# A change to a kernel

A Trainium2 kernel in raw Bass. Each change is traced through the code before it is run; then its result is given, and at the end why.

## The inputs

From the reference program:

~~~python
D_MODEL = 1024
BATCH = 1
SEQ = 256
DEPTH = 2
N_MIXERS = 2
N_MLSTM = (DEPTH + 1) // 2
N_HGRN = DEPTH // 2
CHUNK = 64
M_HEADS = 8
M_DV = D_MODEL // M_HEADS
M_DQK = M_DV // 2
M_QK = M_HEADS * M_DQK
M_V = M_HEADS * M_DV
M_PROJ = 2 * M_QK + 2 * M_V + 2 * M_HEADS
CONV_K = 4
IGATE_CAP = 15.0
HG_EXPAND = 128
HG_HEADS = D_MODEL // HG_EXPAND
HG_DK = HG_EXPAND
HG_DV = D_MODEL // HG_HEADS
HG_PROJ = 2 * HG_HEADS * HG_DK + 2 * D_MODEL
D_FF = 2816
N_EXPERTS = 8
TOP_K = 2
D_FF_EXPERT = D_FF // 2
EPS = 1e-6
NEG = -1e30
F_FLOOR = 1e-30
DEPTH_2 = 1
MEM_LEN = 256
MOBA_HEADS = 8
MOBA_HEAD_DIM = 64
MOBA_BLOCK = 256
MOBA_TOPK = 3
FOX_HEADS = 8
FOX_HEAD_DIM = 64
MEM_HEADS = 4
MEM_HEAD_DIM = 128
Q_BLOCK = 128
ROPE_THETA = 500000.0
ROPE_FRACTION_DIV = 4
N_BRANCHES = 3
D_FF_2 = ((-((-8 * D_MODEL) // 3)) + 255) // 256 * 256
NORM_EPS = 1e-6
MOBA_WIDTH = MOBA_HEADS * MOBA_HEAD_DIM
FOX_WIDTH = FOX_HEADS * FOX_HEAD_DIM
MEM_WIDTH = MEM_HEADS * MEM_HEAD_DIM
def setup_inputs(seed=0):
    out = dict(first_inputs(seed))
    for name, value in second_inputs(seed + 1).items():
        if name != "x":
            out[name + "_2"] = value
    return out
def setup_inputs(seed=0):
    import zlib
    import numpy as np
    out = dict(_drawn_inputs(seed))
    spreads = {}
    factors = {'norm1_w': 3.685,
     'norm2_w': 2.859,
     'm_i_bias': 8.0,
     'm_conv_b': 8.0,
     'm_norm_w': 6.537,
     'h_norm_w': 4.588,
     'g_q_moba_2': 4.199,
     'g_k_moba_2': 5.651,
     'g_q_fox_2': 4.697,
     'g_k_fox_2': 4.615,
     'g_q_mem_2': 8.0,
     'g_k_mem_2': 8.0,
     'g_mem_2': 5.847,
     'b_forget_2': 32.272}
    for name, (base, spread) in spreads.items():
        noise = np.random.default_rng([zlib.crc32(name.encode()), seed]).standard_normal(out[name].shape)
        drawn = base * np.exp(spread * noise) if base else spread * noise
        out[name] = jnp.asarray(drawn.astype(out[name].dtype))
    for name, factor in factors.items():
        out[name] = (out[name] * factor).astype(out[name].dtype)
    return out
~~~

## The kernel

This version passes the check below. Parts that the changes do not touch are left out, as marked.

~~~python
from contextlib import ExitStack
import numpy as np
import concourse.bass as bass
from concourse import mybir
SEQ, D = 256, 1024
KT = D // 128
TT = SEQ // 128
M_HEADS, M_DQK, M_DV = 8, 64, 128
M_QK, M_V = M_HEADS * M_DQK, M_HEADS * M_DV
H_HEADS, H_D = 8, 128
D_FF, N_EXPERTS = 2816, 8
D_GROUP = D_FF // 2
FT = D_GROUP // 128
# ... lines 14 to 20 left out
UNIT = 2048
# ... lines 22 to 25 left out
C_ID, C_CAUSAL, C_CAUSALT, C_COS, C_SIN, C_FOX, C_RANK, C_LEVEL = 0, 128, 256, 384, 400, 416, 434, 448
C_COLS = C_LEVEL + (LEVELS + 1) * 128
BRANCHES = ((0, A_HEADS, A_D, True, False), (A_HEADS, A_HEADS, A_D, True, True),
            (2 * A_HEADS, C_HEADS, C_D, False, False))
NORMED = ((0, 0, A_D, 0, 0, 0), (1, A_D, A_D, 0, 1, 1), (None, 4 * A_D + C_D, C_D, 2, 1, 2),
          (3, 2 * A_D, A_D, 1, 0, 3), (4, 3 * A_D, A_D, 1, 1, 4), (6, 4 * A_D, C_D, 2, 0, 6))
NORM_BEHIND = {entry[5]: n for n, entry in enumerate(NORMED)}
PAIR_HEADS = 2 + 2 + 1 + 2 + 2 + 1 + 2 + 1
PAIR_FFN = PAIR_HEADS + 2 + 2 + 2 + 2
# ... lines 35 to 40 stand in the diff
N_HEADS = len(HEAD_OF)
OUT_OF = tuple(4 * b + (h * BRANCHES[b][2]) // 128 for b, h in HEAD_OF)
OUT_LAST = {max(g for g in range(N_HEADS) if OUT_OF[g] == n): n for n in range(12)}
def gate_units(b):
# ... lines 45 to 47 left out
ATT_UNITS = (gate_units(0) + gate_units(1) + gate_units(2)
# ... lines 49 to 80 left out
def shape_constants():
    c = np.zeros((128, C_COLS), np.float32)
    c[:, C_ID:C_ID + 128] = np.eye(128)
    row, col = np.arange(128)[:, None], np.arange(128)[None, :]
# ... lines 85 to 105 left out
def build(nc, t, out):
    fp, fr, bf, i32 = mybir.dt.float32, mybir.dt.float32r, mybir.dt.bfloat16, mybir.dt.int32
    ALU, ACT, AX = mybir.AluOpType, mybir.ActivationFunctionType, mybir.AxisListType
    ctx = ExitStack()
    with ctx:
        ctx.enter_context(nc.allow_non_contiguous_dma(reason="small parameters"))
        def sb(name, shape, dt=fp):
            return ctx.enter_context(nc.sbuf_tensor(name, shape, dt))
# ... lines 114 to 119 left out
        AH = sb("AH", [128, KT, SEQ], fr)
        AL = sb("AL", [128, KT, SEQ], fr)
        HH = sb("HH", [128, 12, SEQ], fr)
        HL = sb("HL", [128, 12, SEQ], fr)
# ... lines 124 to 126 left out
        ones = sb("ones", [128, SEQ])
        identb = sb("identb", [128, 128], bf)
        maskb = sb("maskb", [128, 2, 128], bf)
        vec = sb("vec", [128, 128])
        adab = sb("adab", [128, 96])
        mod = sb("mod", [128, 4, KT])
# ... lines 133 to 139 stand in the diff
            TS = plain.enter_context(nc.sbuf_tensor("TS", [128, TT, D], fp))
            Z = plain.enter_context(nc.sbuf_tensor("Z", [128, 10240], fp))
        t_high = sb("t_high", [128, TT, D], fr)
        t_low = sb("t_low", [128, TT, D], fr)
        sb("z_front", [128, 5120])
        z_back = sb("z_back", [128, 5120], fr)
        ident = cst[:, C_ID:C_ID + 128]
        ps = ctx.enter_context(nc.psum_tensor("ps", [128, 8, 512], fp))
# ... lines 148 to 152 left out
        gates = col[:, 96:112].rearrange("p (i e) -> p i e", i=TT)
        gcur = col[:, 112:114]
        bias8 = col[:, 114:118]
        lbc = col[:, 120:136]
        lgt = col[:, 136:152].rearrange("p (i e) -> p i e", i=TT)
        oh = col[:, 152:184].rearrange("p (w i e) -> p w i e", w=2, i=TT)
        lg2 = col[:, 184:200].rearrange("p (i e) -> p i e", i=TT)
        io8 = col[:, 200:208]
# ... lines 161 to 168 stand in the diff
        w_used = sem("w_used")
        ada_used = sem("ada_used")
        ada_sum, gate_in = sem("ada_sum"), sem("gate_in")
        ps_free = sem("ps_free")
# ... lines 173 to 175 left out
        vec_step, act_step = sem("vec_step"), sem("act_step")
# ... lines 177 to 195 left out
        pick_set, place_tp, place_set = sem("pick_set"), sem("place_tp"), sem("place_set")
        e_gather, e_high, e_in = sem("e_gather"), sem("e_high"), sem("e_in")
        e_silu, e_prod, e_tp, e_hidden = sem("e_silu"), sem("e_prod"), sem("e_tp"), sem("e_hidden")
        e_set, e_low, e_back = sem("e_set"), sem("e_low"), sem("e_back")
        e_hh, t_split, t_back = sem("e_hh"), sem("t_split"), sem("t_back")
# ... lines 201 to 222 left out
        Y = tok(Z[:, 0:2048])
# ... lines 224 to 227 left out
        e_hid = acc[:, 1, :].rearrange("p (b j n) -> p b j n", b=2, j=TT)
        e_out_h, e_out_l = tok(z_back[:, 0:2048]), tok(z_back[:, 2048:4096])
        chosen, place = tok(z_back[:, 4096:4608]), tok(z_back[:, 4608:5120])
        numbers = Z[:, 4096:4352]
# ... lines 232 to 270 left out
            def next_pair(self):
                p, b = self.pair, self.pb
                self.pair, self.pb = p + 1, (b + 1) % 4
                return p, 2 * b
            def after_groups(self, n, pairs=8):
                w = Walk()
                w.slot, w.hl, w.pb, w.ada, w.depth = self.slot, self.hl, self.pb, self.ada, self.depth
                w.uses = [c + n * (18 // self.depth) for c in self.uses]
                w.unit, w.pair = self.unit + n * 18, self.pair + n * pairs
                w.hidden = self.hidden + (n * 6 if pairs == 8 else 0)
                w.free_at = {(w.slot + k) % w.depth: (w_lo, w.unit - w.depth + k + 1) for k in range(w.depth)}
                return w
        COLS = [(256 * c, min(256, D_GROUP - 256 * c)) for c in range(6)]
        KS = [(4 * g, min(4, FT - 4 * g)) for g in range(3)]
        JOBS = [KT * COLS[j // 2][1] for j in range(12)] + [512 * KS[j % 3][1] for j in range(6)]
        E_COLS = [(512 * c, min(512, D_GROUP - 512 * c)) for c in range(3)]
        E_JOBS = [4 * E_COLS[j // 4][1] for j in range(12)] + JOBS[12:]
        LEAD = 2
# ... lines 289 to 306 left out
            def m_unit(w, wm, k0, nk, c0, n=512):
                slot = load(w, wm[:, k0:k0 + nk, c0:c0 + n], nk * n, lambda r: r.rearrange("p (k n) -> p k n", k=nk))
                u, _ = w.next_unit()
                w.free_at[slot] = (w_lo, u + 1)
# ... lines 311 to 407 left out
        def _(act):
            steps = [0]
            def link(ins):
                steps[0] += 1
                ins.then_inc(act_step, 1)
                act.wait_ge(act_step, steps[0])
# ... lines 414 to 425 left out
            act.activation(cond[:, :], vec[:, V_C:V_C + 8], ACT.Silu).then_inc(cond_set, 1)
            act.dma_start(cst[:, C_ID + 128:], t["shape_consts"][:, C_ID + 128:]).then_inc(cst_in, 16)
            def hi(w, n=UNIT):
                s, full = w.next_raw()
                u, h = w.next_unit()
                act.wait_ge(raw_full[s], full)
                at_least(act, w_used, u - N_HL + 1)
                act.activation(whi[:, h, 0:n], raw_at[s][:, 0:n], ACT.Copy).then_inc(w_hi, 1)
# ... lines 434 to 440 left out
            def root(n, c0=0):
                roots[0] += 1
                act.wait_ge(root_in, roots[0])
                act.activation(rs[:, c0:c0 + n], rs[:, c0:c0 + n], ACT.Sqrt).then_inc(root_out, 1)
# ... lines 445 to 471 left out
            def group(w, side=lambda j: None, begin=0):
                first_unit, first_pb, done = w.unit - begin, w.pb, w.hidden
                def silu(c):
                    act.wait_ge(w_used, first_unit + 2 * c + 2)
                    at_least(act, hid_done, done + c - 1)
                    n, bank = 2 * COLS[c][1], 2 * ((first_pb + c) % 4)
                    act.activation(sil[:, c % 2, 0:n], ps[:, bank, 0:n], ACT.Silu).then_inc(silu_done, 1)
                for j in range(begin, 18):
# ... lines 480 to 482 left out
                    if 3 <= j <= 13 and j % 2:
                        silu((j - 3) // 2)
                w.hidden = done + 6
                for _ in range(8):
# ... lines 487 to 494 stand in the diff
                       .then_inc(e_high, 1)
            def expert(v, e, tiles):
                first = v.unit - LEAD
                banks = [2 * ((v.pb + i) % 4) for i in range(E_PAIRS)]
                def silu(c):
                    act.wait_ge(w_used, first + 4 * c + 2)
                    n = E_COLS[c][1]
                    act.activation(e_hid[:, c % 2, 0:tiles, 0:n], ps[:, banks[(1, 3, 6)[c]]:banks[(1, 3, 6)[c]] + tiles, 0:n],
                                   ACT.Silu).then_inc(e_silu, 1)
                def output(c):
                    act.wait_ge(w_used, first + 12 + 3 * (c + 1))
                    bank = banks[12 + 2 * c]
                    act.activation(e_out_h[:, 0:tiles, 512 * c:512 * c + 512], ps[:, bank:bank + tiles, :],
                                   ACT.Copy).then_inc(e_set, 1)
                def hidden_high(c):
                    act.wait_ge(e_tp, 3 * e + c + 1)
                    nb = E_COLS[c][1] // 128
                    act.activation(HH[:, 4 * c:4 * c + nb, 0:128 * tiles], features_of(banks[(5, 8, 11)[c]], nb, tiles),
                                   ACT.Copy).then_inc(e_hh, 1)
                for j in range(LEAD, 18 + LEAD):
                    hi(v, E_JOBS[j % 18])
                    if j == 3:
                        act.wait_ge(place_tp, e + 1)
                        act.activation(place[:, 0:tiles, :].rearrange("p j t -> p (j t)"), ps[:, banks[0], 0:SEQ * tiles],
                                       ACT.Copy).then_inc(place_set, 1)
# ... lines 520 to 525 left out
                    if j == 14:
                        v.pb = (v.pb + 9) % 4
                        expert_input(v, 2 * e + 2, tiles)
                        hidden_high(2)
                    if j == 17:
# ... lines 531 to 536 stand in the diff
            act.wait_ge(cleared, 2)
            act.dma_start(bias8[0:8, 0:1], t["m_i_bias"].rearrange("o h -> h o")).then_inc(small_in, 16)
            act.dma_start(bias8[32:40, 1:2], t["m_f_bias"].rearrange("o h -> h o")).then_inc(small_in, 16)
            act.dma_start(bias8[0:8, 3:4], t["b_forget_2"].rearrange("o h -> h o")).then_inc(small_in, 16)
            act.dma_start(bias8[32:40, 3:4], t["b_forget_2"].rearrange("o h -> h o")).then_inc(small_in, 16)
# ... lines 542 to 573 left out
            for q in range(2):
                act.wait_ge(conv_done, q + 1)
                act.activation(qk[:, 4 * q:4 * q + 4, :], qk[:, 4 * q:4 * q + 4, :], ACT.Silu).then_inc(qk_silu, 1)
                take(M_BEFORE[9 + 2 * q:11 + 2 * q])
            def values_out(c):
                act.wait_ge(w_used, 6 + 2 * c)
# ... lines 580 to 585 left out
                act.sem_inc(ps_free, 1)
# ... lines 587 to 589 left out
            def output_gate(c):
                act.wait_ge(w_used, 10 + 2 * c)
                act.activation(og[:, :, 512 * c:512 * c + 512], ps[:, 6:8, :], ACT.Tanh, scale=0.5).then_inc(ogs_set, 1)
                act.wait_ge(ogs_set, c + 1)
                act.sem_inc(ps_free, 1)
# ... lines 595 to 660 left out
            act.activation(og, og, ACT.Silu).then_inc(ogs_set, 1)
# ... lines 662 to 686 left out
            act.activation(mm2[:, 3, :], mm2[:, 2, :], ACT.Exp).then_inc(g_act, 1)
# ... lines 688 to 690 left out
            expert_input(w, 0, TT)
            w.pair = PAIR_MOE
            def experts(tiles):
                with act.Fori(0, N_EXPERTS) as e:
                    expert(w.after_groups(e, E_PAIRS), e, tiles)
# ... lines 696 to 702 stand in the diff
            squares(memx)
            second_half(vec[:, V_GMEM:V_GMEM + 8])
            his(w, 2)
            act.wait_ge(a_ready, 2 * 7)
# ... lines 707 to 726 left out
            def exponential(gh):
                _, _, dh, causal, _ = BRANCHES[HEAD_OF[gh][0]]
# ... lines 729 to 737 left out
            def gate(u):
                _, b, c, _ = ATT_UNITS[u]
                act.wait_ge(w_used, first_unit + u + 1)
# ... lines 741 to 743 left out
                act.sem_inc(ps_free, 1)
# ... lines 745 to 763 left out
        def _(pe):
            w = Walk()
            stage = [0]
            def pair(w):
                p, bank = w.next_pair()
                at_least(pe, ps_free, p - 3)
                return bank
            def three(o, sh, sl, mh, ml, first, last):
                pe.matmul(o, sh, mh, start=first, stop=False)
                pe.matmul(o, sh, ml, start=False, stop=False)
                return pe.matmul(o, sl, mh, start=False, stop=last)
# ... lines 775 to 779 left out
            def t_unit(w, bank, n=256):
                u, h = w.next_unit()
                pe.wait_ge(w_lo, u + 1)
                wh = whi[:, h, 0:KT * n].rearrange("p (k n) -> p k n", k=KT)
                wl = wlo[:, h, 0:KT * n].rearrange("p (k n) -> p k n", k=KT)
                for f in range(n // 128):
                    for k in range(KT):
                        if k % 4 == 0:
                            input_half(k // 4)
# ... lines 789 to 795 stand in the diff
                pe.wait_ge(w_lo, u + 1)
                wh = whi[:, h, 0:nk * n].rearrange("p (k n) -> p k n", k=nk)
                wl = wlo[:, h, 0:nk * n].rearrange("p (k n) -> p k n", k=nk)
# ... lines 799 to 806 stand in the diff
                for _ in range(chunks):
                    bank = pair(w)
                    for k0 in range(0, kts, 4):
                        m_unit(w, bank, k0, 4, kts, sh, sl, s0)
# ... lines 811 to 850 left out
            def group(w):
# ... lines 852 to 856 left out
                for c in range(2):
                    bank = pair(w)
                    for k0, nk in KS:
                        if c == 0:
# ... lines 861 to 868 stand in the diff
                        cut = slice(512 * q + 128 * k, 512 * q + 128 * (k + 1))
                        for i in range(TT):
                            pe.matmul(o, t_high[:, i, cut], chosen[:, i, 0:128 * tiles], start=i == 0, stop=False)
                            ins = pe.matmul(o, t_low[:, i, cut], chosen[:, i, 0:128 * tiles], start=False, stop=i == TT - 1)
                    ins.then_inc(e_gather, 1)
            def expert(w, e, tiles):
                def hidden_tp(bank, c):
                    pe.wait_ge(e_prod, 3 * e + c + 1)
                    for b in range(E_COLS[c][1] // 128):
                        for j in range(tiles):
                            c0 = SEQ * (b % 2) + 128 * j
                            ins = pe.transpose(ps[:, bank + b // 2, c0:c0 + 128],
                                               e_hid[:, c % 2, j, 128 * b:128 * (b + 1)], ident)
                    ins.then_inc(e_tp, 1)
# ... lines 883 to 887 left out
                ins.then_inc(place_tp, 1)
                for c, (_, n) in enumerate(E_COLS):
                    for first in (True, False):
                        bank = pair(w)
                        for k0 in (0, 4):
                            if c == 0 and first:
                                pe.wait_ge(e_in, 2 * e + k0 // 4 + 1)
# ... lines 895 to 897 left out
                pe.wait_ge(pick_set, e + 2)
                gather(w, tiles)
                tp_bank = pair(w)
                def put_back(bank, c):
                    pe.wait_ge(e_low, 2 * e + c + 1)
                    for i in range(TT):
                        for j in range(tiles):
                            at_ = place[:, j, 128 * i:128 * (i + 1)]
                            pe.matmul(ps[:, bank + i, :], at_, e_out_h[:, j, 512 * c:512 * c + 512], start=j == 0, stop=False)
                            ins = pe.matmul(ps[:, bank + i, :], at_, e_out_l[:, j, 512 * c:512 * c + 512],
                                            start=False, stop=j == tiles - 1)
                    ins.then_inc(e_back, 1)
                bank = pair(w)
                for k0, nk in KS:
                    pe.wait_ge(e_hidden, 3 * e + 1 + k0 // 4)
                    m_unit(w, bank, k0, nk, FT, HH, HL, tiles=tiles)
                    if k0 == 0:
                        hidden_tp(tp_bank, 2)
                back_bank, bank = pair(w), pair(w)
                for k0, nk in KS:
                    if k0 == KS[-1][0]:
                        pe.wait_ge(place_set, e + 1)
# ... lines 920 to 925 stand in the diff
            pe.transpose(ps[:, bank, 0:128], TS[:, 1, 0:128], ident)
            pe.transpose(ps[:, bank + 1, 0:96], TS[0:96, 1, 128:256], cst[0:96, C_ID:C_ID + 96]).then_inc(rows_t, 1)
            ada_bank = pair(w)
            transposes(w)
# ... lines 930 to 979 left out
            def m_gate_half(n):
                c, k0, i = n // 4, 4 * (n // 2 % 2), n % 2
                if i == 0:
                    if k0 == 0:
                        p, _ = w.next_pair()
                        if c:
                            pe.wait_ge(ps_free, p)
# ... lines 987 to 990 left out
                wh = whi[:, h_, :].rearrange("p (k n) -> p k n", k=4)
                wl = wlo[:, h_, :].rearrange("p (k n) -> p k n", k=4)
                for k in range(4):
                    kk = k0 + k
# ... lines 995 to 1002 left out
            for slot in range(M_HEADS + 1):
# ... lines 1004 to 1009 left out
                if slot == M_HEADS - 1:
                    p, _ = w.next_pair()
# ... lines 1012 to 1072 left out
            for i in range(TT):
                bank = pair(w)
                if i == 0:
                    pe.wait_ge(ps_free, w.pair - 1)
# ... lines 1077 to 1112 left out
            pe.wait_ge(pick_set, 1)
            gather(w, TT)
            assert w.pair == PAIR_MOE
            keep_busy(w, 11)
            def experts(tiles):
                with pe.Fori(0, N_EXPERTS) as e:
                    expert(w.after_groups(e, E_PAIRS), e, tiles)
# ... lines 1120 to 1126 stand in the diff
            new_input()
            m_matrix(w, 2)
            stage[0] += 1
            transposes(w)
# ... lines 1131 to 1154 left out
            pe.wait_ge(ps_free, w.pair)
            def scores(gh):
                b, h = HEAD_OF[gh]
                _, _, dh, causal, fox = BRANCHES[b]
# ... lines 1159 to 1185 left out
            def head_values(gh):
                b, h = HEAD_OF[gh]
                _, _, dh, causal, _ = BRANCHES[b]
# ... lines 1189 to 1201 left out
            def stream_half(u, i):
                kind, b, c, k0 = ATT_UNITS[u]
                if i == 0:
                    if kind == "b":
                        pe.wait_ge(t_y, 4 * b + 4)
                    if k0 == 0:
                        p, _ = w.next_pair()
                        pe.wait_ge(ps_free, p if u < ATT_INSIDE else p - 2)
                    n, unit_at[u] = w.next_unit()
                    pe.wait_ge(w_lo, n + 1)
                wh = whi[:, unit_at[u], :].rearrange("p (k n) -> p k n", k=4)
                wl = wlo[:, unit_at[u], :].rearrange("p (k n) -> p k n", k=4)
                sh, sl, s0, kts = (AH, AL, k0, KT) if kind == "g" else (HH, HL, 4 * b, 4)
# ... lines 1215 to 1218 left out
                if i == 1:
                    ins.then_inc(w_used, 1)
# ... lines 1221 to 1234 left out
            pe.wait_ge(ps_free, w.pair)
# ... lines 1236 to 1250 left out
            new_input(whole=True)
            assert w.pair == PAIR_FFN2 and w.pb == PAIR_FFN2 % 4
            with pe.Fori(0, 2) as e:
                group(w.after_groups(e))
# ... lines 1255 to 1260 stand in the diff
                dve.wait_ge(vec_step, steps[0])
            def both(ins, s, n):
                ins.then_inc(s, 1)
                dve.wait_ge(s, n)
            def free(w, ins):
                w.next_pair()
                ins.then_inc(ps_free, 1)
                dve.wait_ge(ps_free, w.pair)
            def bank_of(w):
                return 2 * w.pb
            def lo(w, n=UNIT):
                s, _ = w.next_raw()
                u, h = w.next_unit()
                dve.wait_ge(w_hi, u + 1)
                dve.tensor_tensor(wlo[:, h, 0:n], raw_at[s][:, 0:n], whi[:, h, 0:n].bitcast(fp), ALU.subtract)\
                   .then_inc(w_lo, 1)
# ... lines 1277 to 1309 left out
            def to_features(w, scale=None, shift=None, split=True, factor=1.0):
                for q in range(2):
                    counts["tp"] += 1
                    if q:
# ... lines 1314 to 1317 left out
                        dve.sem_inc(ps_free, 1)
# ... lines 1319 to 1325 left out
                    for k in range(4):
                        kk = 4 * q + k
# ... lines 1328 to 1647 left out
            for n in range(LEVELS + 2):
# ... lines 1649 to 1656 left out
                for m in ([n - 1] if n <= LEVELS else [n - 1, n]):
                    if m < 0:
                        continue
                    for half_ in range(1 if m == 0 else 2):
# ... lines 1661 to 1666 left out
                        else:
                            c0 = C_LEVEL + 128 * (m - 1)
# ... lines 1669 to 1674 left out
            for i in range(TT):
# ... lines 1676 to 1678 left out
                dve.sem_inc(head_out, 1)
            dve.sem_inc(heads_done, 1)
# ... lines 1681 to 1703 left out
            dve.tensor_tensor(mm2[:, 2, :], mm2[:, 1, :], mm2[:, 0, :], ALU.subtract).then_inc(g_vec, 1)
# ... lines 1705 to 1717 left out
            dve.tensor_tensor_scan(numbers, ones[:, :], ones[:, :], 0.0, ALU.mult, ALU.add)
            dve.memset(slot_of, 0.0)
            both(dve.tensor_tensor(oh[:, 0], oh[:, 0], oh[:, 1], ALU.add), tokens_set, 1)
            dve.wait_ge(small_mm, 3)
            bank = bank_of(w)
# ... lines 1723 to 1734 stand in the diff
            def expert_low(v, n, tiles):
                for q in range(2):
                    dve.wait_ge(e_high, n + q + 1)
                    low, high = (a[:, 4 * q:4 * q + 4, 0:128 * tiles] for a in (AL, AH))
                    dve.tensor_tensor(low, features_of(bank_of(v), 4, tiles), high.bitcast(fp), ALU.subtract).then_inc(e_in, 1)
                    v.next_pair()
                    dve.wait_ge(e_in, n + q + 1)
                    dve.sem_inc(ps_free, 1)
            def expert(v, e, tiles):
                first = v.unit - LEAD
                def product(c):
                    dve.wait_ge(e_silu, 3 * e + c + 1)
                    dve.wait_ge(w_used, first + 4 * c + 4)
                    _, _ = v.next_pair()
                    bank = bank_of(v)
                    v.next_pair()
                    n = E_COLS[c][1]
                    dve.tensor_tensor(e_hid[:, c % 2, 0:tiles, 0:n], e_hid[:, c % 2, 0:tiles, 0:n],
                                      ps[:, bank:bank + tiles, 0:n], ALU.mult).then_inc(e_prod, 1)
                    dve.wait_ge(e_prod, 3 * e + c + 1)
                    dve.sem_inc(ps_free, 2)
                def split(c):
                    dve.wait_ge(e_hh, 3 * e + c + 1)
                    nb = E_COLS[c][1] // 128
                    hh, hl = (a[:, 4 * c:4 * c + nb, 0:128 * tiles] for a in (HH, HL))
                    dve.tensor_tensor(hl, features_of(bank_of(v), nb, tiles), hh.bitcast(fp), ALU.subtract)\
                       .then_inc(e_hidden, 1)
                    dve.wait_ge(e_hidden, 3 * e + c + 1)
                    v.next_pair()
                    dve.sem_inc(ps_free, 1)
                def output_low(c):
                    dve.wait_ge(e_set, 2 * e + c + 1)
                    bank = bank_of(v)
                    cut = slice(512 * c, 512 * c + 512)
                    dve.tensor_tensor(e_out_l[:, 0:tiles, cut], ps[:, bank:bank + tiles, :],
                                      e_out_h[:, 0:tiles, cut].bitcast(fp), ALU.subtract).then_inc(e_low, 1)
                    v.next_pair()
                    dve.wait_ge(e_low, 2 * e + c + 1)
                    dve.sem_inc(ps_free, 1)
                def add_back(c):
                    dve.wait_ge(e_back, 2 * e + c + 1)
# ... lines 1776 to 1782 stand in the diff
                for j in range(LEAD, 18 + LEAD):
                    lo(v, E_JOBS[j % 18])
                    if j == 3:
                        dve.wait_ge(place_set, e + 1)
# ... lines 1787 to 1793 stand in the diff
                        product(1)
                        split(0)
                    if j == 13:
                        product(2)
                        split(1)
                    if j == 14:
                        expert_low(v, 2 * e + 2, tiles)
                        split(2)
                    if j == 17:
                        output_low(0)
                    if j == 18:
# ... lines 1805 to 1811 stand in the diff
            expert_low(w, 0, TT)
            assert w.pair == PAIR_MOE
            LINKS = 2
            def experts(tiles):
                base = steps[0]
                with dve.Fori(0, N_EXPERTS) as e:
                    steps[0] = base + e * LINKS
                    dve.wait_ge(ps_free, w.pair + e * E_PAIRS)
                    expert(w.after_groups(e, E_PAIRS), e, tiles)
                steps[0] = base
# ... lines 1822 to 1828 stand in the diff
            dve.wait_ge(ps_free, w.pair)
            normalise(memx)
            for i in range(TT):
                ins = dve.tensor_tensor(Y[:, i, :], Y[:, i, :], GB[:, 1, :], ALU.mult)
# ... lines 1833 to 1843 left out
            for c in range(2):
# ... lines 1845 to 1847 left out
                dve.wait_ge(w_used, first_unit + 2 * c + 2)
# ... lines 1849 to 2018 left out
~~~

## The check

Each version is built for the chip and then run in the instruction-level simulator with its race detector on. The run must end, and the outputs must be finite and agree with the reference within bounds. A version can fail by a data race, a semaphore race, a deadlock, NaN or inf, wrong values, a read of memory that it has not written, or a refusal by the build. The simulator fills memory that was never written with NaN and refuses most reads of bytes that still belong to an earlier tile.

## Change 1, to the kernel above

~~~diff
--- before.py
+++ after.py
@@ -35,6 +35,10 @@
 PAIR_LEVELS = PAIR_FFN + 16 + 4 + 2 + 4 + 4
 PAIR_MOE = PAIR_LEVELS + 2 * LEVELS + 3 + 2 + 2 + 2 + 2 + 1 + 2 + 1 + 2
 E_PAIRS = 16
+E_GATE = ((1, 3, 6), (14, 16, 19))
+E_TP = ((5, 8, 9), (18, 21, 23))
+E_DOWN = ((10, 12), (24, 26))
+E_GATHER = (22, 27)
 PAIR_ATT = PAIR_MOE + E_PAIRS * N_EXPERTS + 2 + 2 + 2 + 7 + 1 + 6
 PAIR_FFN2 = PAIR_ATT + 12 + 2 + 2 + 2
 HEAD_OF = tuple((b, h) for b, (_, n, _, _, _) in enumerate(BRANCHES) for h in range(n))
@@ -133,7 +137,7 @@
         cond = sb("cond", [128, KT])
         wsm = sb("wsm", [128, KT, 88])
         gains = sb("gains", [128, 4 * A_D + 2 * C_D])
-        col = sb("col", [128, 292])
+        col = sb("col", [128, 304])
         crowded = sb("crowded", [128, 1], i32)
         with ExitStack() as plain:
             AF = plain.enter_context(nc.sbuf_tensor("AF", [128, KT, SEQ], fp))
@@ -161,8 +165,10 @@
         mm2 = col[:, 208:224].rearrange("p (w i) -> p w i", w=8)
         scl = col[:, 224:232]
         ones2 = col[:, 232:234]
-        slot_of = col[:, 272:290].rearrange("p (i e) -> p i e", i=TT)
-        slot_cur = col[:, 290:292]
+        slot_of = col[:, 272:292].rearrange("p (i e) -> p i e", i=TT)
+        slot_cur = col[:, 292:296].rearrange("p (i x) -> p i x", i=TT)
+        gate_cur = col[:, 296:300].rearrange("p (i x) -> p i x", i=TT)
+        crowd_f = col[:, 300:301]
         ms, nt = col[:, 240:256], col[:, 256:272]
         raw_full = [sem(f"raw_full{i}") for i in range(N_RAW_E)]
         w_hi, w_lo = sem("w_hi"), sem("w_lo")
@@ -487,8 +493,8 @@
                     w.next_pair()
             def features_of(bank, n, tiles):
                 return ps[:, bank:bank + 2, :].rearrange("p b (k t) -> p (b k) t", k=2)[:, 0:n, 0:128 * tiles]
-            def expert_input(v, n, tiles):
-                for q in range(2):
+            def expert_input(v, n, tiles, qs=(0, 1)):
+                for q in qs:
                     act.wait_ge(e_gather, n + q + 1)
                     _, bank = v.next_pair()
                     act.activation(AH[:, 4 * q:4 * q + 4, 0:128 * tiles], features_of(bank, 4, tiles), ACT.Copy)\
@@ -531,6 +537,48 @@
                         output(0)
                     if j == 18:
                         output(1)
+            def two_experts(v, e):
+                first = v.unit - LEAD
+                banks = [2 * ((v.pb + i) % 4) for i in range(2 * E_PAIRS)]
+                def silu(x, c):
+                    act.wait_ge(w_used, first + 18 * x + 4 * c + 2)
+                    n, bank = E_COLS[c][1], banks[E_GATE[x][c]]
+                    act.activation(e_hid[:, c % 2, x, 0:n], ps[:, bank, 0:n], ACT.Silu).then_inc(e_silu, 1)
+                def output(x, c):
+                    act.wait_ge(w_used, first + 18 * x + 12 + 3 * (c + 1))
+                    act.activation(e_out_h[:, x, 512 * c:512 * c + 512], ps[:, banks[E_DOWN[x][c]], :], ACT.Copy)\
+                       .then_inc(e_set, 1)
+                def hidden_high(x, c):
+                    act.wait_ge(e_tp, 6 * e + 3 * x + c + 1)
+                    nb = E_COLS[c][1] // 128
+                    act.activation(HH[:, 4 * c:4 * c + nb, 128 * x:128 * x + 128], features_of(banks[E_TP[x][c]], nb, 1),
+                                   ACT.Copy).then_inc(e_hh, 1)
+                def next_input(q):
+                    act.wait_ge(e_gather, 2 * e + 2 + q + 1)
+                    act.activation(AH[:, 4 * q:4 * q + 4, :], features_of(banks[E_GATHER[q]], 4, TT), ACT.Copy)\
+                       .then_inc(e_high, 1)
+                for x in range(2):
+                    for j in range(LEAD, 18 + LEAD):
+                        hi(v, E_JOBS[j % 18])
+                        if j == 3 and x == 0:
+                            act.wait_ge(place_tp, e + 1)
+                            act.activation(place[:, :, :].rearrange("p j t -> p (j t)"), ps[:, banks[0], :], ACT.Copy)\
+                               .then_inc(place_set, 1)
+                        if j in (4, 8, 12):
+                            silu(x, j // 4 - 1)
+                        if j == 10:
+                            hidden_high(x, 0)
+                        if j == 13:
+                            hidden_high(x, 1)
+                        if j == 14:
+                            if x:
+                                next_input(0)
+                            hidden_high(x, 2)
+                        if j == 17:
+                            output(x, 0)
+                        if j == 18:
+                            output(x, 1)
+                next_input(1)
             w = Walk()
             act.wait_ge(x_in, 16)
             squares(X)
@@ -696,7 +744,8 @@
             with act.If(crowd > 0):
                 experts(TT)
             with act.Else():
-                experts(1)
+                with act.Fori(0, N_EXPERTS // 2) as e:
+                    two_experts(w.after_groups(2 * e, E_PAIRS), e)
             w = w.after_groups(N_EXPERTS, E_PAIRS)
             w.depth = N_RAW
             act.wait_ge(mem_in, 16)
@@ -789,7 +838,7 @@
                         ins = three(ps[:, bank, SEQ * f:SEQ * (f + 1)], wh[:, k, 128 * f:128 * (f + 1)],
                                     wl[:, k, 128 * f:128 * (f + 1)], AH[:, k, :], AL[:, k, :], k == 0, k == KT - 1)
                 ins.then_inc(w_used, 1)
-            def m_unit(w, bank, k0, nk, kts, sh=AH, sl=AL, s0=0, n=512, tiles=TT):
+            def m_unit(w, bank, k0, nk, kts, sh=AH, sl=AL, s0=0, n=512, tiles=TT, t0=0):
                 u, h = w.next_unit()
                 if sh is AH:
                     input_half(k0 // 4)
@@ -799,8 +848,8 @@
                 for i in range(tiles):
                     for k in range(nk):
                         kk = k0 + k
-                        ins = three(ps[:, bank + i, 0:n], sh[:, s0 + kk, 128 * i:128 * (i + 1)],
-                                    sl[:, s0 + kk, 128 * i:128 * (i + 1)], wh[:, k, :], wl[:, k, :],
+                        cut = slice(128 * (t0 + i), 128 * (t0 + i + 1))
+                        ins = three(ps[:, bank + i, 0:n], sh[:, s0 + kk, cut], sl[:, s0 + kk, cut], wh[:, k, :], wl[:, k, :],
                                     kk == 0, kk == kts - 1)
                 ins.then_inc(w_used, 1)
             def m_matrix(w, chunks, kts=KT, sh=AH, sl=AL, s0=0):
@@ -861,8 +910,8 @@
                             pe.wait_ge(hid_done, done + min(6, (k0 + nk + 1) // 2))
                         m_unit(w, bank, k0, nk, FT, HH, HL)
                 w.hidden = done + 6
-            def gather(w, tiles):
-                for q in range(2):
+            def gather(w, tiles, qs=(0, 1)):
+                for q in qs:
                     bank = pair(w)
                     for k in range(4):
                         o = ps[:, bank + k // 2, SEQ * (k % 2):SEQ * (k % 2) + 128 * tiles]
@@ -920,6 +969,61 @@
                         put_back(back_bank, 0)
                     m_unit(w, bank, k0, nk, FT, HH, HL, tiles=tiles)
                 put_back(pair(w), 1)
+            def two_experts(w, e):
+                def hidden_tp(bank, x, c):
+                    pe.wait_ge(e_prod, 6 * e + 3 * x + c + 1)
+                    for b in range(E_COLS[c][1] // 128):
+                        c0 = SEQ * (b % 2)
+                        ins = pe.transpose(ps[:, bank + b // 2, c0:c0 + 128], e_hid[:, c % 2, x, 128 * b:128 * (b + 1)], ident)
+                    ins.then_inc(e_tp, 1)
+                def put_back(bank, x, c):
+                    pe.wait_ge(e_low, 4 * e + 2 * x + c + 1)
+                    for i in range(TT):
+                        at_ = place[:, x, 128 * i:128 * (i + 1)]
+                        pe.matmul(ps[:, bank + i, :], at_, e_out_h[:, x, 512 * c:512 * c + 512], start=True, stop=False)
+                        ins = pe.matmul(ps[:, bank + i, :], at_, e_out_l[:, x, 512 * c:512 * c + 512], start=False, stop=True)
+                    ins.then_inc(e_back, 1)
+                begin = w.pair
+                bank = pair(w)
+                for i in range(TT):
+                    for x in range(2):
+                        ins = pe.transpose(ps[:, bank, SEQ * x + 128 * i:SEQ * x + 128 * (i + 1)],
+                                           chosen[:, i, 128 * x:128 * (x + 1)].bitcast(fp), ident)
+                ins.then_inc(place_tp, 1)
+                for x in range(2):
+                    if x:
+                        late = pair(w)
+                    for c, (_, n) in enumerate(E_COLS):
+                        for first in (True, False):
+                            bank = pair(w)
+                            for k0 in (0, 4):
+                                if x == 0 and c == 0 and first:
+                                    pe.wait_ge(e_in, 2 * e + k0 // 4 + 1)
+                                m_unit(w, bank, k0, 4, KT, n=n, tiles=1, t0=x)
+                                if x and c == 0 and first and k0 == 0:
+                                    put_back(late, 0, 1)
+                        if c:
+                            hidden_tp(pair(w), x, c - 1)
+                    if x:
+                        pe.wait_ge(pick_set, e + 2)
+                        gather(w, TT, (0,))
+                    tp_bank, bank = pair(w), pair(w)
+                    for k0, nk in KS:
+                        pe.wait_ge(e_hidden, 6 * e + 3 * x + 1 + k0 // 4)
+                        m_unit(w, bank, k0, nk, FT, HH, HL, tiles=1, t0=x)
+                        if k0 == 0:
+                            hidden_tp(tp_bank, x, 2)
+                    back_bank, bank = pair(w), pair(w)
+                    for k0, nk in KS:
+                        if k0 == KS[-1][0]:
+                            if x == 0:
+                                pe.wait_ge(place_set, e + 1)
+                            put_back(back_bank, x, 0)
+                        m_unit(w, bank, k0, nk, FT, HH, HL, tiles=1, t0=x)
+                gather(w, TT, (1,))
+                put_back(pair(w), 1, 1)
+                for _ in range(3):
+                    w.next_pair()
             pe.wait_ge(cst_in, 16)
             pe.wait_ge(rows_in, 12 * 16)
             bank = pair(w)
@@ -1120,7 +1224,8 @@
             with pe.If(crowd > 0):
                 experts(TT)
             with pe.Else():
-                experts(1)
+                with pe.Fori(0, N_EXPERTS // 2) as e:
+                    two_experts(w.after_groups(2 * e, E_PAIRS), e)
             w = w.after_groups(N_EXPERTS, E_PAIRS)
             transposes(w, 8)
             keep_busy(w, 4)
@@ -1255,6 +1360,8 @@
         @block.vector
         def _(dve):
             steps = [0]
+            def link_count(n):
+                dve.sem_inc(vec_step, n)
             def link(ins):
                 steps[0] = steps[0] + 1
                 ins.then_inc(vec_step, 1)
@@ -1723,12 +1830,30 @@
             dve.tensor_tensor(slot_of[:, :, 0:8], ps[:, bank, 0:16].rearrange("p (i e) -> p i e", i=TT), oh[:, 0], ALU.mult)
             free(w, dve.tensor_reduce(mm2[:, 0, 0:1], ps[:, bank, 16:24], AX.X, ALU.max))
             both(dve.tensor_scalar(crowded[:, :], mm2[:, 0, 0:1], 128.0, None, ALU.is_gt), crowd_set, 1)
+            link(dve.tensor_scalar(crowd_f, mm2[:, 0, 0:1], 128.0, None, ALU.is_gt))
             def choose(e, tiles):
                 cut = slice(e, e + 1) if isinstance(e, int) else bass.ds(e, 1)
-                link(dve.tensor_copy(slot_cur, slot_of[:, :, cut].rearrange("p i o -> p (i o)")))
+                link(dve.tensor_copy(slot_cur[:, :, 0:1], slot_of[:, :, cut]))
                 for i in range(TT):
-                    ins = dve.tensor_scalar(chosen[:, i, 0:128 * tiles], numbers[:, 0:128 * tiles], slot_cur[:, i:i + 1],
+                    ins = dve.tensor_scalar(chosen[:, i, 0:128 * tiles], numbers[:, 0:128 * tiles], slot_cur[:, i, 0:1],
                                             None, ALU.is_equal)
+                ins.then_inc(pick_set, 1)
+            def choose_two(e):
+                link(dve.tensor_copy(slot_cur, slot_of[:, :, bass.ds(2 * e, 2)]))
+                for x in range(2):
+                    for i in range(TT):
+                        ins = dve.tensor_scalar(chosen[:, i, 128 * x:128 * x + 128], numbers[:, 0:128], slot_cur[:, i, x:x + 1],
+                                                None, ALU.is_equal)
+                ins.then_inc(pick_set, 1)
+            def choose_first():
+                dve.tensor_copy(slot_cur[:, :, 0:1], slot_of[:, :, 0:1])
+                second = slot_cur[:, :, 1:2]
+                link(dve.scalar_tensor_tensor(second, slot_of[:, :, 0:1], -128.0, slot_of[:, :, 1:2], ALU.add, ALU.subtract))
+                link(dve.scalar_tensor_tensor(second, second, crowd_f, slot_of[:, :, 1:2], ALU.mult, ALU.add))
+                for x in range(2):
+                    for i in range(TT):
+                        ins = dve.tensor_scalar(chosen[:, i, 128 * x:128 * x + 128], numbers[:, 0:128], slot_cur[:, i, x:x + 1],
+                                                None, ALU.is_equal)
                 ins.then_inc(pick_set, 1)
             def features_of(bank, n, tiles):
                 return ps[:, bank:bank + 2, :].rearrange("p b (k t) -> p (b k) t", k=2)[:, 0:n, 0:128 * tiles]
@@ -1776,7 +1901,7 @@
                     bank = bank_of(v)
                     cut = slice(512 * c, 512 * c + 512)
                     for i in range(TT):
-                        ins = dve.scalar_tensor_tensor(Y[:, i, cut], ps[:, bank + i, :], gcur[:, i:i + 1], Y[:, i, cut],
+                        ins = dve.scalar_tensor_tensor(Y[:, i, cut], ps[:, bank + i, :], gate_cur[:, i, 0:1], Y[:, i, cut],
                                                        ALU.mult, ALU.add)
                     v.next_pair()
                     ins.then_inc(ps_free, 1)
@@ -1787,7 +1912,7 @@
                         v.next_pair()
                         dve.sem_inc(ps_free, 1)
                         choose(e + 1, tiles)
-                        link(dve.tensor_copy(gcur, gates[:, :, bass.ds(e, 1)].rearrange("p i o -> p (i o)")))
+                        link(dve.tensor_copy(gate_cur[:, :, 0:1], gates[:, :, bass.ds(e, 1)]))
                     if j == 6:
                         product(0)
                     if j == 10:
@@ -1805,7 +1930,84 @@
                         add_back(0)
                         output_low(1)
                 add_back(1)
-            choose(0, TT)
+            def two_experts(v, e):
+                first = v.unit - LEAD
+                def product(x, c):
+                    dve.wait_ge(e_silu, 6 * e + 3 * x + c + 1)
+                    dve.wait_ge(w_used, first + 18 * x + 4 * c + 4)
+                    v.next_pair()
+                    bank = bank_of(v)
+                    v.next_pair()
+                    n = E_COLS[c][1]
+                    dve.tensor_tensor(e_hid[:, c % 2, x, 0:n], e_hid[:, c % 2, x, 0:n], ps[:, bank, 0:n], ALU.mult)\
+                       .then_inc(e_prod, 1)
+                    dve.wait_ge(e_prod, 6 * e + 3 * x + c + 1)
+                    dve.sem_inc(ps_free, 2)
+                def split(x, c):
+                    dve.wait_ge(e_hh, 6 * e + 3 * x + c + 1)
+                    nb = E_COLS[c][1] // 128
+                    hh, hl = (a[:, 4 * c:4 * c + nb, 128 * x:128 * x + 128] for a in (HH, HL))
+                    dve.tensor_tensor(hl, features_of(bank_of(v), nb, 1), hh.bitcast(fp), ALU.subtract).then_inc(e_hidden, 1)
+                    dve.wait_ge(e_hidden, 6 * e + 3 * x + c + 1)
+                    v.next_pair()
+                    dve.sem_inc(ps_free, 1)
+                def output_low(x, c):
+                    dve.wait_ge(e_set, 4 * e + 2 * x + c + 1)
+                    cut = slice(512 * c, 512 * c + 512)
+                    dve.tensor_tensor(e_out_l[:, x, cut], ps[:, bank_of(v), :], e_out_h[:, x, cut].bitcast(fp), ALU.subtract)\
+                       .then_inc(e_low, 1)
+                    v.next_pair()
+                    dve.wait_ge(e_low, 4 * e + 2 * x + c + 1)
+                    dve.sem_inc(ps_free, 1)
+                def add_back(x, c):
+                    dve.wait_ge(e_back, 4 * e + 2 * x + c + 1)
+                    bank = bank_of(v)
+                    cut = slice(512 * c, 512 * c + 512)
+                    for i in range(TT):
+                        ins = dve.scalar_tensor_tensor(Y[:, i, cut], ps[:, bank + i, :], gate_cur[:, i, x:x + 1], Y[:, i, cut],
+                                                       ALU.mult, ALU.add)
+                    v.next_pair()
+                    ins.then_inc(ps_free, 1)
+                def next_low(q):
+                    dve.wait_ge(e_high, 2 * e + 2 + q + 1)
+                    low, high = (a[:, 4 * q:4 * q + 4, :] for a in (AL, AH))
+                    dve.tensor_tensor(low, features_of(bank_of(v), 4, TT), high.bitcast(fp), ALU.subtract).then_inc(e_in, 1)
+                    v.next_pair()
+                    dve.wait_ge(e_in, 2 * e + 2 + q + 1)
+                    dve.sem_inc(ps_free, 1)
+                for x in range(2):
+                    for j in range(LEAD, 18 + LEAD):
+                        lo(v, E_JOBS[j % 18])
+                        if x and j == 2:
+                            add_back(0, 1)
+                        if x == 0 and j == 3:
+                            dve.wait_ge(place_set, e + 1)
+                            v.next_pair()
+                            dve.sem_inc(ps_free, 1)
+                            choose_two(e + 1)
+                            link(dve.tensor_copy(gate_cur, gates[:, :, bass.ds(2 * e, 2)]))
+                        if j == 6:
+                            product(x, 0)
+                        if j == 10:
+                            product(x, 1)
+                            split(x, 0)
+                        if j == 13:
+                            product(x, 2)
+                            split(x, 1)
+                        if j == 14:
+                            if x:
+                                next_low(0)
+                            split(x, 2)
+                        if j == 17:
+                            output_low(x, 0)
+                        if j == 18:
+                            add_back(x, 0)
+                            output_low(x, 1)
+                next_low(1)
+                add_back(1, 1)
+                dve.wait_ge(ps_free, v.pair)
+                dve.sem_inc(ps_free, 3)
+            choose_first()
             dve.wait_ge(sum_clear, 2)
             dve.wait_ge(crowd_set, 1)
             crowd = dve.value_load(crowded[0:1, 0:1], min_val=0, max_val=1)
@@ -1822,7 +2024,13 @@
             with dve.If(crowd > 0):
                 experts(TT)
             with dve.Else():
-                experts(1)
+                base = steps[0]
+                with dve.Fori(0, N_EXPERTS // 2) as e:
+                    steps[0] = base + e * LINKS
+                    dve.wait_ge(ps_free, w.pair + e * (2 * E_PAIRS))
+                    two_experts(w.after_groups(2 * e, E_PAIRS), e)
+                steps[0] = base
+                link_count(N_EXPERTS // 2 * LINKS)
             steps[0] += LINKS * N_EXPERTS
             w = w.after_groups(N_EXPERTS, E_PAIRS)
             w.depth = N_RAW
~~~

### Trace

1. The hunks, in order.
 - Constants E_GATE, E_TP, E_DOWN, E_GATHER: bank-pair indices over 32 pairs.
 - `col` grows from 292 to 304 columns (48 bytes per partition). `slot_of` becomes [2,10], `slot_cur` [2,2] at 292:296, `gate_cur` [2,2] at 296:300, `crowd_f` 300:301.
 - ACT: `expert_input` gains `qs`; new `two_experts`, called over 4 trips in the Else.
 - PE: `m_unit` gains `t0`, `gather` gains `qs`; new `two_experts`, with the same Else.
 - DVE: `link_count`, `crowd_f`, a new `choose`, `choose_two`, `choose_first`, `gate_cur` in `add_back`, `two_experts`, and an Else with step accounting.

2. PE pair numbering. The place transposes take 0. At x=0, c=0 takes 1,2; c=1 takes 3,4 and transpose 5; c=2 takes 6,7 and transpose 8; `tp_bank, bank` are 9,10; `back_bank, bank` are 11,12. At x=1, `late` is 13; then 14,15; 16,17,18; 19,20,21; gather 22; 23,24; 25,26. The tail is gather 27, `put_back(pair(w), 1, 1)` 28, and three `next_pair` for 29..31. The total is 32 = 2·E_PAIRS. E_GATE (1,3,6),(14,16,19), E_TP (5,8,9),(18,21,23), E_DOWN (10,12),(24,26) and E_GATHER (22,27) all match. Since 32 mod 4 is 0, `w.pb` is right on each trip.

3. DVE pair numbering. Place frees 0 at j=3; product 1,2; product 3,4 and split 5; product 6,7 and split 8; split 9; output_low 10; add_back 11; output_low 12. At x=1, j=2, `add_back(0, 1)` is 13; then 14,15; 16,17,18; 19,20,21; `next_low(0)` 22; split 23; 24; 25; 26; `next_low(1)` 27; `add_back(1, 1)` 28. That is 29 frees, then `wait_ge(ps_free, v.pair)` and `sem_inc(ps_free, 3)`: 32. The order equals PE's, so every `bank_of(v)` names the pair that PE filled.

4. Can PE's pair p, which waits for `ps_free` p-3, deadlock? Pair 7 needs 3 freed: `product(0,1)` waits `w_used` first+8, and ten units are used by then. Pairs 9 and 10 need 5 and 6: `product(0,2)` at j=13 needs 12 units used, which they are. Pair 13 needs 9: split 2 at j=14, whose transpose follows unit 12. Pair 14 needs 10: `output_low(0,0)` at j=17, after 15 units. Pair 15 needs 11: `add_back(0,0)` at j=18, after the put-back that precedes unit 17.
 After unit 18 `put_back(late, 0, 1)` waits `e_low` 4e+2, from `output_low(0,1)` at j=18. That needs `lo` of unit 18, already done, and ACT's `output(0,1)`, which waits for the 18 units before it, also used. Pair 17 needs 13, freed at x=1, j=2 after `lo` of unit 20. `hi` there needs `w_used` first+21-N_HL; N_HL is left out, but two slots would suffice with 19 units used. Pair 26 needs 22, freed by `next_low(0)`; pair 27 needs 23; pair 28 needs 24. No cycle appears.

5. The trip boundary. For e=0 to e=1, pair 32 waits for 29, which `add_back(1,1)` supplies; pair 33 waits for 30 and needs the `sem_inc` of 3. Can the engine's increment and the sequencer's cross? `dve.wait_ge(ps_free, v.pair)` stands between them, and the next trip begins with `wait_ge(ps_free, w.pair + e * (2 * E_PAIRS))`. Other add_backs are followed by a wait on a later DVE instruction's semaphore before the next `sem_inc`. Ordered.

6. Stage semaphores. Per trip `e_silu`, `e_prod`, `e_tp`, `e_hh` and `e_hidden` rise by 6, and waits use 6e+3x+c+1. `e_set`, `e_low` and `e_back` rise by 4, in the order (0,0),(0,1),(1,0),(1,1) on all engines. `e_gather`, `e_high` and `e_in` rise by 2 from a base of 2; at e=1 PE waits for `e_in` 3 and 4. `pick_set` is 1 after `choose_first`, and `choose_two(e+1)` makes it e+2, which gather awaits. Units: two runs of 18, with `first + 18 * x`, match 36 units per trip; `after_groups(2*e)` adds 36e. Later waits on these `e_*` semaphores are not visible in the printed lines.

7. Is AH overwritten while x=1 still reads it? `next_input(0)` waits for `e_gather`, raised by pair 22's gather, which PE issues after unit 29, the last AH reader. The Trainium skill's TensorE page states that MATMULs complete in program order, so all AH and AL reads are done. AL is written after `e_high`. Closed.

8. Other reuse. `e_hid[:, 0, x]` is rewritten by silu c=2 at ACT j=12, after ACT waited for `e_tp` of c=0 at j=10. The odd half is rewritten next trip, after `hidden_high(x,1)`. HH columns 128x are rewritten after `output(x,1)` waited for all of expert x's units of the previous trip. `e_out_h[:, x]` is rewritten after a `w_used` wait that follows the older put-back in PE order; `e_out_l` follows through `e_set`. `place` is written after `place_tp` e+1, itself after the old `put_back(1,1)`. `chosen` is rewritten after `place_set`, hence after the transposes and the earlier gather. All ordered.

9. Layout. The place transposes fill `SEQ * x + 128 * i`, 512 columns, read as (j t). `at_ = place[:, x, 128*i:...]` then has the 128 slots of expert x on partitions. The gather over 256 chosen columns puts expert x at AH columns 128x, which `m_unit` reads with `t0=x`, writing only `bank`. silu, product and output read only `bank`. Transposes write 128 columns at 256 steps, and `features_of(..., 1)` reads those alone; c=2 has nb=3 on both sides. No unwritten PSUM is read. Each `put_back` bank starts with start=True and accumulates once; the open gate group lies in another pair.

10. `choose_first`. The scalar copy into column 0 has no semaphore of its own: is it settled when the comparisons read it? Two later linked instructions are waited on, and the skill calls VectorE strict FIFO, so the older copy has finished. The second column is (slot0-128-slot1)·crowd+slot1. With crowd 0 it is slot1; with crowd 1 it is slot0-128, so comparing with 1..128 equals comparing slot0 with 129..256. Absent tokens give 0 or -128 and match nothing. `crowd_f` is linked before use. It must hold on every partition; the matmul behind `ps[:, bank, 16:24]` is left out, though the reduce reads all 128 partitions.

11. Indices and operands. On the last trip `choose_two(4)` reads `bass.ds(8, 2)`: columns 8 and 9 of ten, zero from `memset(slot_of, 0.0)`, since only 0:8 is written. `gates` reads 6:8 of 8. `gate_cur` is linked before the first `add_back`, and the trip's last add_back precedes the next copy. Every DVE op has at most one PSUM tensor input, and each scalar is [128,1] fp32.

12. Links. `choose_two` and the gate copy make two per trip, so four trips give 8. `link_count(8)` brings the total to `LINKS * N_EXPERTS` = 16, agreeing with `steps[0] += 16` on either branch. No over-count and no missing wait.

13. Weighing. The riskiest new access is the early AH write inside the second expert; it is closed by `act.wait_ge(e_gather, 2 * e + 2 + q + 1)` behind unit 29. The held `late` pair is closed by the `add_back(0, 1)` at j=2. What remains open is only in lines left out: the spread of the counts over partitions, and later users of the `e_*` counts. The forecast is a pass.

Verdict before the run: it passes the check (chance of passing: 83 in 100).

### Result

The version passed the check. It also gave the right result on a Trainium2 chip.

## Why change 1 passed

A near version failed with a semaphore race:

~~~text
SemaphoreRace: PE (I-6099) waits for semaphore $112 ps_free >= 111, which can be met by DVE (I-10700) (incremented it to 109), DVE (I-10710) (incremented it to 110), DVE (I-10713) (incremented it to 111) and also by DVE (I-10700) (incremented it to 109), DVE (I-10710) (incremented it to 110), DVE (I-10715) (incremented it to 114): on hardware the wait may pass after either.
~~~

From that version to this one:

~~~diff
--- before.py
+++ after.py
@@ -2006,7 +2006,5 @@
                 next_low(1)
                 add_back(1, 1)
-                for _ in range(3):
-                    v.next_pair()
-                dve.wait_ge(e_back, 4 * e + 4)
+                dve.wait_ge(ps_free, v.pair)
                 dve.sem_inc(ps_free, 3)
             choose_first()
~~~

The most fragile place is the end of a trip in the vector engine's `two_experts`. `add_back(1, 1)` raises `ps_free` with an engine instruction, `ins.then_inc(ps_free, 1)`, and just below it `dve.sem_inc(ps_free, 3)` credits the three empty pairs. The PSUM skill page says that the sequencer waits for earlier instructions to be dispatched, not completed, so the 3 could land first.

`dve.wait_ge(ps_free, v.pair)` prevents this. The visible code frees 29 pairs per trip, so `v.pair` is the trip's start plus 29, a count reached only when the last `scalar_tensor_tensor` has completed.

The near version had `dve.wait_ge(e_back, 4 * e + 4)` there. `add_back(1, 1)` had already waited for that value, 4e + 2 + 1 + 1, so it ordered nothing. The message fits: 109 and 110 are likely `output_low(1, 1)` and `next_low(1)`, 111 (I-10713) `add_back(1, 1)`, and 114 (I-10715) the `sem_inc` of 3. The PE wait for 111 is likely the next trip's first `pair(w)`, pair 32, which waits for the start plus 29. The rule on semaphores comes from the message; why the two increments can cross comes from the skill page.

The trace in hindsight. The forecast was right. Step 5 decided it: it asked whether "the engine's increment and the sequencer's cross" and closed on the line in which the near version differs. Step 3's 29 frees and step 5's "pair 32 waits for 29" recount correctly. Step 13 ranked the early AH write as riskiest, while the near version broke at the place of step 5.

Step 4 rested on N_HL, step 6 on later users of the `e_*` counts and step 10 on the matmul behind `crowd_f`, all left out; step 10 also leaned on FIFO order for the unlinked copy. The pass settles these for the simulated run, and the right result on the chip agrees for that run.

To carry over. Where a bare `sem_inc` follows an engine instruction's `then_inc` on the same semaphore and a wait can be met by either, check that a wait that needs that instruction's own completion, or an explicit drain, stands between them, or that the `sem_inc` is ordered after every wait that the instruction's increment helps to meet. A wait already met by the instruction's inputs orders nothing.
